# A change to a kernel

A Trainium2 kernel in Tile. Each change is traced through the code before it is run; then its result is given, and at the end why.

## The inputs

From the reference program:

~~~python
D_MODEL = 1024
BATCH = 1
SEQ = 1024
DEPTH = 1
N_META = 16
BLOCK = 128
WINDOW = 128
HEAD_DIM = 64
A_HEADS = D_MODEL // 256
A_V_DIM = 2 * HEAD_DIM
A_WIDTH = A_HEADS * A_V_DIM
B_HEADS = D_MODEL // 128
B_KV_HEADS = max(1, B_HEADS // 4)
B_GROUP = B_HEADS // B_KV_HEADS
B_WIDTH = B_HEADS * HEAD_DIM
D_FF = -(-8 * D_MODEL // (3 * 256)) * 256
EPS = 1e-6
QA_W = A_HEADS * 2 * HEAD_DIM
KA_W = A_HEADS * 2 * HEAD_DIM
VA_W = A_WIDTH
QB_W = B_WIDTH
KB_W = B_KV_HEADS * HEAD_DIM
VB_W = B_KV_HEADS * HEAD_DIM
GATE_W = D_MODEL
PROJ_W = QA_W + KA_W + VA_W + QB_W + KB_W + VB_W + 2 * GATE_W
kernel_name = "hybrid_diffattn_swa_gated_encoder"
_drawn_inputs = setup_inputs
def setup_inputs(seed: int = 0) -> dict:
    key = jax.random.key(seed)
    ks = jax.random.split(key, 20)
    def w(k, shape, fan_in):
        return jax.random.normal(k, shape, jnp.float32) * (fan_in ** -0.5)
    def gain(k, shape):
        return 1.0 + 0.02 * jax.random.normal(k, shape, jnp.float32)
    return {
        "x": jax.random.normal(ks[0], (BATCH, SEQ, D_MODEL), jnp.float32),
        "meta_tokens": jax.random.normal(ks[1], (N_META, D_MODEL), jnp.float32),
        "norm_mix": gain(ks[2], (DEPTH, D_MODEL)),
        "w_in": w(ks[3], (DEPTH, D_MODEL, PROJ_W), D_MODEL),
        "lambda_q1": 0.1 * jax.random.normal(ks[4], (DEPTH, HEAD_DIM), jnp.float32),
        "lambda_k1": 0.1 * jax.random.normal(ks[5], (DEPTH, HEAD_DIM), jnp.float32),
        "lambda_q2": 0.1 * jax.random.normal(ks[6], (DEPTH, HEAD_DIM), jnp.float32),
        "lambda_k2": 0.1 * jax.random.normal(ks[7], (DEPTH, HEAD_DIM), jnp.float32),
        "subln_gain": gain(ks[8], (DEPTH, A_V_DIM)),
        "sink_logits": 0.5 * jax.random.normal(ks[9], (DEPTH, B_HEADS), jnp.float32),
        "w_branch_a": w(ks[10], (DEPTH, A_WIDTH, D_MODEL), A_WIDTH),
        "w_branch_b": w(ks[11], (DEPTH, B_WIDTH, D_MODEL), B_WIDTH),
        "w_out": w(ks[12], (DEPTH, D_MODEL, D_MODEL), D_MODEL),
        "norm_ffn": gain(ks[13], (DEPTH, D_MODEL)),
        "w_ff_gate": w(ks[14], (DEPTH, D_MODEL, D_FF), D_MODEL),
        "w_ff_up": w(ks[15], (DEPTH, D_MODEL, D_FF), D_MODEL),
        "w_ff_down": w(ks[16], (DEPTH, D_FF, D_MODEL), D_FF),
        "norm_final": gain(ks[17], (D_MODEL,)),
    }
def setup_inputs(seed=0):
    import zlib
    import numpy as np
    out = dict(_drawn_inputs(seed))
    spreads = {}
    factors = {'norm_mix': 3.231,
     'lambda_k1': 3.904,
     'lambda_q2': 4.143,
     'subln_gain': 6.242,
     'sink_logits': 64.0,
     'norm_ffn': 3.974,
     'norm_final': 8.264}
    for name, (base, spread) in spreads.items():
        noise = np.random.default_rng([zlib.crc32(name.encode()), seed]).standard_normal(out[name].shape)
        drawn = base * np.exp(spread * noise) if base else spread * noise
        out[name] = __import__('jax').numpy.asarray(drawn.astype(out[name].dtype))
    for name, factor in factors.items():
        out[name] = (out[name] * factor).astype(out[name].dtype)
    return out
~~~

## The kernel

This version passes the check below. Parts that the changes do not touch are left out, as marked.

~~~python
from contextlib import ExitStack
from itertools import chain
import concourse.bass as bass
import concourse.tile as tile
from concourse import mybir
from concourse.masks import make_identity
from concourse._compat import with_exitstack
F32 = mybir.dt.float32
F32R = mybir.dt.float32r
BF16 = mybir.dt.bfloat16
I32 = mybir.dt.int32
AF = mybir.ActivationFunctionType
# ... lines 13 to 16 left out
P = 128
S = 1024
D = 1024
NM = 16
L = S + NM
DC = D // P
NT = S // P
HD = 64
AH = 4
BH = 8
BG = 2
FF = 2816
NF = FF // P
EPS = 1e-6
LAMBDA_INIT = 0.2
FAR = 1e32
SC = 5
N_WAIT = 3
PP2 = 2
COMBINE_POOL = (0, 1, 2, 3)
SLOTS = "sgsgsngsgsstntnt"
S_BUFS = (2, 2)
AT_BUFS = 2
G_BUFS = 2
GK_BUFS = 3
GR_BUFS = 5
# ... lines 43 to 49 stand in the diff
QK_BUFS = 3
W_BUFS = 2
X_BUFS = 2
T_LAG = 1
V_AT = 2
E_STEPS = 1
# ... lines 56 to 63 stand in the diff
SCHED = dict(schedule_with_timeline_sim=True)
C_QA, C_KA, C_VA, C_QB, C_KB, C_VB, C_GA, C_GB = 0, 512, 1024, 1536, 2048, 2176, 2304, 3328
@with_exitstack
def encoder_block(ctx: ExitStack, tc: tile.TileContext, x, meta, norm_mix, w_in, lq1, lk1, lq2, lk2,
                  subln, sink, w_ba, w_bb, w_o, norm_ffn, w_g, w_u, w_d, norm_final, out, dbg=None):
    nc = tc.nc
    x = x[0]
    out = out[0]
    w_in, w_ba, w_bb, w_o = w_in[0], w_ba[0], w_bb[0], w_o[0]
    w_g, w_u, w_d = w_g[0], w_u[0], w_d[0]
    def f32(ap):
        return ap.bitcast(F32)
    def pool(name, side="left", space=None, bufs=1):
        kw = {} if space is None else {"space": space}
        if space is not DRAM:
            kw["reuse_waits"] = "tile"
        cm = tc.tile_pool(name=name, bufs=bufs, side=side, **kw)
        p = cm.__enter__()
        return p, lambda: cm.__exit__(None, None, None)
# ... lines 83 to 85 left out
    def bank(p, tag, name, bufs):
        return p.tile([P, 512], F32, tag=tag, name=name, bufs=bufs)
    qa_d = [dram.tile([2, P, S], F32, name=f"qa_d{h}") for h in range(AH)]
    ka_d = [dram.tile([2, P, L], F32, name=f"ka_d{h}") for h in range(AH)]
    va_d = [dram.tile([P, 2, 9, P], F32, name=f"va_d{h}") for h in range(AH)]
    g_d = [dram.tile([P, S], F32, name=f"g_d{i}") for i in range(16)]
    ts_d = {p: dram.tile([P, 2, 4, 512], F32, name=f"ts_d{p}") for p in (5, 6, 7, 4)}
    ws_d = [dram.tile([P, 4, 4, P], F32, name=f"ws_d{k}") for k in range(8)]
    ya_d = [dram.tile([P, S], F32, name=f"ya_d{h}") for h in range(4)]
    yb_d = [dram.tile([2 * P, S], F32, name=f"yb_d{g}") for g in range(BG)]
# ... lines 96 to 101 left out
    def split(hi, lo, src, lo_eng):
        nc.scalar.activation(hi, src, AF.Copy)
        lo_eng.tensor_tensor(lo, src, f32(hi), ALU.subtract)
    def rstd_of(ss, n, parts, name):
        r = small.tile([P, 1], F32, tag="rstd", name=name)
        nc.gpsimd.tensor_scalar(r[:parts], ss, 1.0 / n, EPS, ALU.mult, ALU.add)
        nc.gpsimd.tensor_tensor(r[:parts], r[:parts], neg_half[:parts, 0:1], ALU.pow)
        return r
    def row(p, src, n, name):
        t = p.tile([P, n], F32, name=name, bufs=1)
        nc.sync.dma_start(t, src.broadcast_to([P, n]))
        return t
    def normed(p, src, parts, gain, name, tag="xn", bufs=2, on_pool=False):
        xn = p.tile([P, D], F32, tag=tag, name=f"xn_{name}", bufs=bufs)
        ss = small.tile([P, 1], F32, tag="ss", name=f"ss_{name}")
        nc.scalar.activation(xn[:parts], src, AF.Square, accum_out=ss[:parts])
        r = rstd_of(ss[:parts], D, parts, f"rstd_{name}")
        if on_pool:
            nc.gpsimd.tensor_scalar(xn[:parts], src, r[:parts], 1.0, ALU.mult, ALU.mult)
            nc.gpsimd.tensor_tensor(xn[:parts], xn[:parts], gain[:parts], ALU.mult)
        else:
            nc.vector.scalar_tensor_tensor(xn[:parts], src, r[:parts], gain[:parts], ALU.mult, ALU.mult)
        return xn
    def transposed(pp, xn, parts, hi, lo, at, name):
        for b in range(2):
            pt = pp(f"ptn_{name}_{b}").rearrange("p (c t) -> p c t", c=4)
            for c in range(4):
                k = 4 * b + c
                nc.tensor.transpose(pt[:, c, :parts], xn[:parts, k * P:(k + 1) * P], ident[:parts, :parts])
            h = hi[:, 4 * b:4 * b + 4, at:at + parts]
            nc.scalar.activation(h, pt[:, :, :parts], AF.Copy)
            nc.vector.tensor_tensor(lo[:, 4 * b:4 * b + 4, at:at + parts], pt[:, :, :parts], f32(h), ALU.subtract)
    acon, close_acon = pool("acon", "right")
    hpool, close_hpool = pool("hpool", "right")
    wpool, close_wpool = pool("wpool", "right")
    stage, close_stage = pool("stage", "right")
    psum2 = None
    psum1, close_psum1 = pool("psum1", space=PSUM)
    def pp_bank(name):
        return bank(psum1, "pp", name, 3 if psum1 is not psum2 else PP2)
    hT_hi = hpool.tile([P, DC, L], F32R, name="hT_hi")
    hT_lo = hpool.tile([P, DC, L], F32R, name="hT_lo")
# ... lines 144 to 149 left out
    def prep(col, name, p=None, lo_eng=None):
        w = wpool.tile([P, DC, P], F32, tag="w", name=f"w_{name}", bufs=2)
        if isinstance(col, tuple):
            for i, k in enumerate(col):
                nc.sync.dma_start(w[:, 4 * i:4 * i + 4], g_weights(k, 1, 0, P))
        else:
            nc.sync.dma_start(w, w_in[:, col:col + P].rearrange("(c p) n -> p c n", p=P))
        if p:
            both = p.tile([P, 2, DC, P], F32R, tag="k0", name=f"wb_{name}", bufs=1)
            wh, wl = both[:, 0], both[:, 1]
        else:
            wh = wpool.tile([P, DC, P], F32R, tag="wh", name=f"wh_{name}", bufs=W_BUFS)
            wl = wpool.tile([P, DC, P], F32R, tag="wl", name=f"wl_{name}", bufs=W_BUFS)
        split(wh, wl, w, lo_eng or nc.gpsimd)
        return wh, wl
# ... lines 165 to 173 left out
    def ensure(n):
        while order and len(prepped) < n:
            col = order.pop(0)
            prepped[col] = prep(col, f"c{col[0] if isinstance(col, tuple) else col}", lo_eng=nc.vector if col in on_vector else None)
    turning_v = []
    def project_steps(col, chunks, name, evac):
        wh, wl = prepped.pop(col)
        terms = [(wh, hT_hi), (wh, hT_lo), (wl, hT_hi)]
        for at, n in chunks:
            ps = pp_bank(f"pp_{name}_{at}")
            for c in range(DC):
                for i, (a, b) in enumerate(terms):
                    nc.tensor.matmul(ps[:, :n], a[:, c, :], b[:, c, at:at + n],
                                     start=(c == 0 and i == 0), stop=(c == DC - 1 and i == 2))
                if c == DC - 1:
                    evac(ps[:, :n], at, n)
                yield
    def project(col, chunks, name, evac):
        ensure(1)
        for i, _ in enumerate(project_steps(col, chunks, name, evac)):
            if i % DC == V_AT and turning_v:
                next(turning_v[0], None)
        ensure(W_BUFS - 1)
    def evac_split(scale, consume):
        def run(ps, at, n):
            st = stage.tile([P, 2, 512], F32R, tag="qk", name="qk_stage", bufs=QK_BUFS)
            hi, lo = st[:, 0, :n], st[:, 1, :n]
            if scale is None:
                nc.scalar.activation(hi, ps, AF.Copy)
                nc.vector.tensor_tensor(lo, ps, f32(hi), ALU.subtract)
            else:
                nc.scalar.activation(hi, ps, AF.Copy, scale=scale)
                nc.vector.scalar_tensor_tensor(lo, ps, scale, f32(hi), ALU.mult, ALU.subtract)
            consume(f32(st), at, n)
        return run
    def project_v(col, name, evac):
        vt = vtpool.tile([P, L + NM], F32, tag="vt", name=f"vt_{name}", bufs=1)
        project(col, K_CHUNKS, name, lambda ps, at, n: nc.scalar.copy(vt[:, at:at + n], ps))
        nc.vector.tensor_copy(vt[:, L:L + NM], vt[:, S:L])
        def turn():
            for b in range(3):
                nb = 4 if b < 2 else 1
                kp = P if b < 2 else 2 * NM
                pt = pp_bank(f"pv_{name}_{b}").rearrange("p (c t) -> p c t", c=4)
                for i in range(nb):
                    k = 4 * b + i
                    nc.tensor.transpose(pt[:kp, i, :], vt[:, k * P:k * P + kp], ident)
                evac(pt[:kp, :nb, :], 4 * b, nb, kp)
# ... lines 222 to 227 left out
    lowpool, close_low = pool("lowpool")
    for tag, size in (("k1", 2304), ("k0", 2080)):
        lowpool.tile([P, size], F32, tag=tag, name=f"{tag}_first", bufs=1)
    vtpool, close_vt = pool("vtpool")
    bpool, close_bpool = pool("bpool")
    kb = [(bpool if g else lowpool).tile([P, 2, NT, 144], F32R, tag=("k1", "kb")[g], name=f"kb{g}", bufs=1) for g in range(BG)]
# ... lines 234 to 238 left out
    def kb_consume(st, at, n):
        b0, nb = at // P, n // P
        for g in range(BG):
            rows = slice(64 * g, 64 * g + 64)
# ... lines 243 to 249 left out
    def vb_evac(pt, k0, nb, kp):
        for g in range(BG):
            src = pt[:, :, 64 * g:64 * g + 64]
# ... lines 253 to 272 left out
    def attend_b(g, t, qb):
        nm = f"{g}_{t}"
# ... lines 275 to 278 left out
        tb = tbx[:, j0:j0 + nb, :].rearrange("p j k -> p (j k)")
# ... lines 280 to 304 left out
        def finish():
            py = bank(psum1, "by", f"bpy_{nm}", 1)
            blocks = [(k, P, (k - b0) * 144) for k in range(b0, b1)] + [(8, P, (t - b0) * 144 + P)]
            for k, kp, o in blocks:
                pt = bank(psum1, "bt", f"bpt_{nm}_{k}", 2).rearrange("p (r t) -> p r t", r=4)
# ... lines 310 to 341 left out
        p, tag, bufs = (vtpool, "vt", 1) if i % 3 == 2 else (bpool, "bs", 2)
# ... lines 343 to 358 left out
    for _ in range(15):
# ... lines 360 to 371 left out
    for _ in range(7):
# ... lines 373 to 452 left out
    def token_sums(c):
        tt = nc.gpsimd.tensor_tensor
        def new(name):
            return tpool.tile([P, 512], F32, tag="ta", name=f"ta{name}_{c}", bufs=3)
        def part(hl, kh, half):
# ... lines 458 to 512 left out
    G_OUT = {2: (0, 0), 5: (1, 1), 3: (0, 1), 1: (0, 0), 6: (0, 1), 7: (1, 1), 4: (1, 0)}
# ... lines 514 to 519 left out
    def g_weights(k, kh, c0, cn):
        at = (C_GB, C_GA)[k // 4] + k % 4 * 256 + c0
        return w_in[kh * 512:kh * 512 + 512, at:at + cn].rearrange("(c p) n -> p c n", p=P)
    raw_s = {}
    def load_s(n):
        k, c = n // 2, n % 2 * 2
        raw = raw_s[n] = tpool.tile([P, 2, 2, 256], F32, tag="to", name=f"gw_{k}_{c}", bufs=2)
        for kh in range(2):
            nc.sync.dma_start(raw[:, kh], g_weights(k, kh, 0, 256)[:, c:c + 2])
    def weight_sums(n):
        k, c = n // 2, n % 2 * 2
        raw, tt = raw_s.pop(n), nc.gpsimd.tensor_tensor
        a11, a21, a12, a22 = (raw[:, i, :, j * P:j * P + P] for i in range(2) for j in range(2))
        out = [tpool.tile([P, 2, 2, P], F32, tag="ta", name=f"gs{j}_{k}_{c}", bufs=3) for j in range(2)]
        s1, s2, s3, s4 = (x[:, i] for x in out for i in range(2))
# ... lines 535 to 540 left out
    def g_place(p, k):
        row, half = G_OUT[p]
        return g_d[2 * k + row][:, half * 512:half * 512 + 512]
    def g_load(n, raw=None):
        p, k = order_g[n]
        if raw is None:
            raw = gpool.tile([P, 512], F32, tag="gr", name=f"gr{p}_{k}", bufs=GR_BUFS)
        raw = raw.rearrange("p (c n) -> p c n", n=P)
# ... lines 549 to 551 left out
    def g_split(n, op=None):
# ... lines 553 to 557 left out
        if p in (1, 6, 7):
            kept = g_kept[p, k] = gpool.tile([P, 512], F32, tag="gk", name=f"gk{p}_{k}", bufs=GK_BUFS)
# ... lines 560 to 624 left out
    for k in range(0, 6, 2):
        ensure(1)
        wh, wl = prepped.pop((k, k + 1))
# ... lines 628 to 669 left out
    gpool, close_gpool = pool("gpool", "right")
# ... lines 671 to 675 left out
    def load_w(raw, o, src):
        nc.sync.dma_start(raw.rearrange("p (c n) -> p c n", n=P), src[:, o * P:(o + 1) * P].rearrange("(c p) n -> p c n", p=P))
    def branch_w(p, o, src, nme, raw=None):
        if raw is None:
            raw = raw_tile(f"wbr{nme}_{o}")[:, 0:512]
            load_w(raw, o, src)
        w = raw.rearrange("p (c n) -> p c n", n=P)
        wh = p.tile([P, 2, 4, P], F32R, tag="wh", name=f"wbh{nme}_{o}", bufs=WB_BUFS)
        split(wh[:, 0], wh[:, 1], w, nc.vector if nme == "a" and o >= 4 else nc.gpsimd)
        return wh
    def branch_mm(ps, w, src, tk):
        for j in range(4):
            for n, (a, b) in enumerate(((0, 0), (0, 1), (1, 0))):
                nc.tensor.matmul(ps, w[:, a, j, :], src(j, b, tk),
                                 start=(j == 0 and n == 0), stop=(j == 3 and n == 2))
    def scores_a(h, t, ld, s):
        slope = 2.0 ** -(2 * (h + 1))
        qs, ks, _ = ld
        nm = f"{h}_{t}"
        mn = small.tile([P, 2, 4], F32, tag="amn", name=f"amn_{nm}")
        dn = small.tile([P, 2], F32, tag="adn", name=f"adn_{nm}")
        u0 = 896 - t * P
        for m in (1, 0):
            s[m] = s0s[t % 2] if m == 0 else apool2.tile([P, L], F32, tag="s1", name=f"as1_{nm}", bufs=S_BUFS[1])
            low = far_a
            for i, (k0, n) in enumerate(A_CHUNKS):
                ps = bank(psum2, "sc", f"aps_{nm}_{m}_{k0}", SC)
# ... lines 703 to 706 left out
                nc.vector.tensor_tensor_reduce(s[m][:, k0:k0 + n], ps[:, :n], far_by, slope, low,
                                               ALU.add, ALU.min, mn[:, m, i:i + 1])
# ... lines 709 to 717 left out
        nc.vector.scalar_tensor_tensor(s[0][:, 0:L], s[0][:, 0:L], dn[:, 0:1], s[1][:, 0:L], ALU.mult, ALU.add)
        nc.vector.tensor_copy(s[0][:, L:L + 2 * NM].rearrange("p (a k) -> p a k", a=2),
                              s[0][:, S:L].unsqueeze(1).broadcast_to([P, 2, NM]))
    def transpose_a(h, t, s, at_):
        i = t % 2
        for b in range(3):
            nb = 4 if b < 2 else 1
            kp = P
            pt = bank(psum2, "sc", f"apt_{h}_{t}_{b}", SC).rearrange("p (k t) -> p k t", k=4)
            for j in range(nb):
                k = 4 * b + j
                nc.tensor.transpose(pt[:kp, j, :], s[:, k * P:k * P + kp], ident)
            hi = at_[:kp, 4 * b:4 * b + nb, 0, i * P:(i + 1) * P]
            lo = at_[:, 4 * b:4 * b + nb, 1, i * P:(i + 1) * P] if b < 2 else hi[:NM]
            nc.scalar.activation(hi, pt[:kp, :nb], AF.Copy)
            nc.vector.tensor_tensor(lo, pt[:lo.shape[0], :nb], f32(hi)[:lo.shape[0]], ALU.subtract)
            yield
    def values_a(h, t, v, at_, py):
        cols = slice(t % 4 // 2 * 256, t % 4 // 2 * 256 + 256)
        for part in range(3):
            for k in range(3 * part, 3 * part + 3):
# ... lines 739 to 743 left out
    def normed_a(h, c, py):
        nm = f"{h}_{c}"
        ysq = apool2.tile([P, 512], F32, tag="ysq", name=f"ysq_{nm}", bufs=1)
        nc.scalar.activation(ysq, py, AF.Square)
        yg = apool2.tile([P, 512], F32, tag="yg", name=f"yg_{nm}", bufs=2)
        nc.scalar.activation(yg, py, AF.Copy, scale=gsub)
        yield
        pst = bank(psum2, "sc", f"apst_{nm}", SC)
        for i in range(4):
            nc.tensor.matmul(pst[:, i:i + 1], ysq[:, i * P:(i + 1) * P], ones, start=True, stop=True)
        f = small.tile([P, 4], F32, tag="af", name=f"af_{nm}", bufs=2)
        nc.vector.tensor_scalar(f, pst[:, 0:4], 1.0 / P, EPS, ALU.mult, ALU.add)
        nc.gpsimd.tensor_tensor(f, f, neg_half, ALU.pow)
        for _ in range(N_WAIT):
            yield
        pf = bank(psum2, "sc", f"apf_{nm}", SC)
        for i in range(4):
            nc.tensor.transpose(pf[:, i * P:(i + 1) * P], f[:, i:i + 1].broadcast_to([P, P]), ident)
# ... lines 762 to 773 left out
    def later(done):
        h, t, s, at_, v = done
        if t % 4 == 1:
            acc[0] = bank(psum2, "acc", f"apy_{h}_{t}", 1)
# ... lines 778 to 782 left out
    tiles, turning, tail = [], iter(()), []
    def step_tail():
        while tail and next(tail[0], True):
            tail.pop(0)
    for n in range(AH * NT + T_LAG):
        scoring, turning = iter(()), iter(())
        if n < AH * NT:
            h, t = divmod(n, NT)
# ... lines 791 to 794 left out
            if t % 2 == 0:
                at_ = apool3.tile([P, 9, 2, 256], F32R, tag="at", name=f"at{h}_{t}", bufs=AT_BUFS)
            s = [None, None]
            tiles.append((h, t, s, at_, ld[2]))
            scoring = scores_a(h, t, ld, s)
            if n == AH * NT - 1:
                yb_raw = [lowpool.tile([P, 2, S], F32, tag=f"k{m}", name=f"yb_raw{m}", bufs=1) for m in (1, 0)]
# ... lines 802 to 805 left out
        for what in SLOTS:
            if what == "s":
                next(scoring, None)
            elif what == "t":
                next(turning, None)
            elif what == "n":
# ... lines 812 to 814 left out
        for _ in scoring:
            pass
        if n == AH * NT - 1:
            for g in range(BG):
                nc.sync.dma_start(yb_raw[g], yb_d[g].rearrange("(j p) s -> p j s", p=P))
        for _ in turning:
            pass
        if n >= T_LAG and tiles[n - T_LAG][1] % 2:
            tail.append(later(tiles[n - T_LAG]))
    n_gates[0] += HOLD
    raw_w = []
    while tail:
        step_tail()
        fill(3)
        if g_done[0] == len(order_g) and not raw_w:
            raw_w += [gpool.tile([P, 512], F32, tag="gr", name=f"raw_w{o}", bufs=GR_BUFS) for o in range(2)]
            for o in range(2):
                load_w(raw_w[o], o, w_bb)
    order_pe.__exit__(None, None, None)
    close_apool3()
    close_apool2()
    close_apool()
# ... lines 837 to 843 stand in the diff
    close_psum2()
    close_gpool()
# ... lines 846 to 853 stand in the diff
    def op_tile(name):
# ... lines 855 to 866 stand in the diff
    for h in range(2):
        cols = slice(h * 512, h * 512 + 512)
        for j in range(4):
            split(yb_t[j][:, 0, cols], yb_t[j][:, 1, cols], yb_raw[j // 2][:, j % 2, cols], nc.vector)
    def yb(j, b, tk):
        return yb_t[j][:, b, tk]
    ya_t, raw_ya = {}, {}
    def load_ya(half):
        for i in range(2):
            raw_ya[half, i] = raw_tile(f"raw_ya{half}_{i}")
            for k in range(2):
                nc.sync.dma_start(raw_ya[half, i][:, k * 512:k * 512 + 512], ya_d[2 * i + k][:, half * 512:half * 512 + 512])
    def split_ya(half, j, p):
        ya_t[half, j] = p.tile([P, 2, 512], F32R, name=f"ya{half}_{j}")
        split(ya_t[half, j][:, 0], ya_t[half, j][:, 1], raw_ya[half, j // 2][:, j % 2 * 512:j % 2 * 512 + 512], nc.vector)
    def ya(j, b, tk):
        return ya_t[tk.start // 512, j][:, b]
    def gated(i, o, half, w, src):
        tk = slice(half * 512, half * 512 + 512)
        gt = ypool.tile([P, 512], F32, tag="gt", name=f"gt_{i}_{o}_{half}", bufs=GT_BUFS)
        nc.sync.dma_start(gt, g_d[8 * i + o][:, tk])
        nc.scalar.activation(gt, gt, AF.Sigmoid)
        ps = ps_bank(f"ppa_{o}_{half}_{i}")
        branch_mm(ps, w, src, tk)
        return gt, ps, tk
    order_pe = tc.manual_schedule(engines={mybir.EngineType.PE})
    order_pe.__enter__()
    for o in range(DC):
        w = first_w[o] if o < 2 else branch_w(ypool, o, w_bb, "b")
        for half in range(2):
# ... lines 897 to 944 stand in the diff
    first, rest, order_pm = (1, 2), (6, 5, 7, 3, 4), (1, 2, 6, 5, 7, 3, 4)
    N_EARLY = 3
    order_f = [(0, p, i) for p in first for i in range(2)]
    order_f += [(fp, p, i) for fp in range(1, N_EARLY) for i in range(2) for p in first]
    order_f += [(fp, p, i) for fp in range(N_EARLY) for p in rest for i in range(2)]
    order_f += [(fp, p, i) for fp in range(N_EARLY, NJ) for p in first + rest for i in range(2)]
    nf = len(order_f)
    steps = [("f", s) for s in order_f] + [("d", (p, j)) for p in order_pm for j in range(NJ)]
    a_d = {p: [dram.tile([P, 512], F32, name=f"aop_{p}_{j}") for j in range(NJ)] for p in order_pm}
    ops, prepared, used, loaded, freed = {}, [0], [0], [0], [0]
    def prepare(limit=OP_BUFS):
        while prepared[0] < len(steps):
            kind, s = steps[prepared[0]]
            need = 1 if kind == "f" else 2
            if used[0] + need > limit or (kind == "d" and prepared[0] >= nf + loaded[0]):
                break
            used[0] += need
            ops[kind, s] = weights(s[2], s[0], s[1]) if kind == "f" else ops_pm(*s)
            prepared[0] += 1
# ... lines 964 to 970 stand in the diff
            w = ahead.rearrange("p (c n) -> p c n", n=P)
            nc.sync.dma_start(w, src[:, fp * 256:fp * 256 + P].rearrange("(c p) n -> p c n", p=P))
            raws[i, fp, 0], raws[i, fp, 1] = w[:, 0:4], w[:, 4:8]
            return
        for kh in range(2):
            w = raw_tile(f"wf{i}_{fp}_{kh}").rearrange("p (c n) -> p c n", n=256)
            nc.sync.dma_start(w, src[kh * 512:kh * 512 + 512, fp * 256:fp * 256 + 256].rearrange("(c p) n -> p c n", p=P))
            raws[i, fp, kh] = w
    def weights(i, fp, p):
        if (p == 1 and fp) or (p == 6 and fp < N_EARLY):
            load_unit(i, fp, raw_tile(f"wf{i}_{fp}") if p == 1 and fp < N_EARLY else None)
        nm = f"{i}_{fp}_{p}"
        tt = nc.vector.tensor_tensor
        a11, a12 = (raws[i, fp, kh][:, :, 0:P] for kh in range(2))
# ... lines 985 to 991 stand in the diff
        elif p == 5:
            src = temps[i, fp]
        elif p == 3:
            tt(a12, a12, a11, ALU.subtract)
        op = op_tile(f"wop_{nm}").rearrange("p a (c n) -> p a c n", n=P)
        split(op[:, 0], op[:, 1], src, nc.gpsimd)
        return op
    wt, late, raws_d = {}, [], {}
    def load_d(p, j):
        ra = raws_d[p, j] = raw_tile(f"ra_{p}_{j}")
        def block(row, col, out):
            r = (2 * j + row) * P
            nc.sync.dma_start(out, w_d[r:r + P, col * 512:col * 512 + 512])
        nc.sync.dma_start(ra[:, 0:512], a_d[p][j])
        if p == 1:
            block(0, 0, ra[:, 512:])
            if wt:
                block(0, 1, wt["c"][:, j])
            else:
                missing.append(lambda: block(0, 1, wt["c"][:, j]))
        elif p == 2:
# ... lines 1013 to 1015 left out
    def ops_pm(p, j):
        nm = f"{p}_{j}"
        tt = nc.vector.tensor_tensor
        ra = raws_d.pop((p, j))
# ... lines 1020 to 1022 left out
        if p == 1:
            right = tmp
            later(lambda: tt(wt["a"][:, j], wt["c"][:, j], tmp, ALU.subtract))
        elif p == 2:
            right = wt["d"][:, j]
            later(lambda: tt(wt["e"][:, j], wt["b"][:, j], wt["a"][:, j], ALU.subtract))
        elif p == 6:
            right = wt["e"][:, j]
            later(lambda: tt(wt["d"][:, j], wt["d"][:, j], wt["e"][:, j], ALU.subtract))
        elif p == 5:
            right = wt["a"][:, j]
            later(lambda: tt(wt["c"][:, j], wt["b"][:, j], wt["c"][:, j], ALU.subtract))
        else:
            right = wt[{3: "b", 7: "c", 4: "d"}[p]][:, j]
        oa, ob = op_tile(f"oa_{nm}"), op_tile(f"ob_{nm}")
        split(oa[:, 0], oa[:, 1], left, nc.gpsimd if p in (7, 3, 4) else nc.vector)
        split(ob[:, 0], ob[:, 1], right, nc.vector)
        if p > 1:
            freed[0] += 1
        else:
            late.append(lambda: freed.__setitem__(0, freed[0] + 1))
        return oa, ob
    def four(t):
        return t.rearrange("p (c t) -> p c t", c=4)
    xns, sums_t, held = {}, {}, {}
    def norm_f(t):
        xn = raw_tile(f"xn_f{t}")
        ss = small.tile([P, 1], F32, tag="ss", name=f"ss_f{t}")
        nc.scalar.activation(xn, h2[t], AF.Square, accum_out=ss)
        r = rstd_of(ss, D, P, f"rstd_f{t}")
# ... lines 1053 to 1066 stand in the diff
            pts.append(pt)
            if b or not half:
                op = b22 if half else (b11, b21)[b]
                nc.scalar.activation(op[:, 0, :, cols], pt, AF.Copy)
                nc.vector.tensor_tensor(op[:, 1, :, cols], pt, f32(op[:, 0, :, cols]), ALU.subtract)
            if not half:
                nc.scalar.copy(four(kept[:, b * 512:b * 512 + 512]), pt)
# ... lines 1074 to 1080 stand in the diff
        nc.vector.tensor_tensor(t2, pts[1], t1, ALU.subtract)
# ... lines 1082 to 1119 stand in the diff
            split(t_ops[p][:, 0, :, cols], t_ops[p][:, 1, :, cols], sums_t[u][p], nc.gpsimd if p == 4 else nc.vector)
    st = {}
    def product_f(fp, p, i):
        op, b = ops.pop(("f", (fp, p, i))), b_ops[p]
        u = st.setdefault((i, fp), {})
# ... lines 1125 to 1131 stand in the diff
                nc.tensor.matmul(ps, op[:, x, c, :], b[:, y, c, :], start=(p in (1, 2, 5) and c == 0 and n == 0),
                                 stop=(p in (4, 2, 3) and c == 3 and n == 2), skip_group_check=True)
        g = st.setdefault(("c", fp), {})
        def result(key, src, other=None):
            if i == 0:
                c = g[key] = c_tile(f"c_{nm}_{key}")
                if other is not None:
                    nc.vector.tensor_tensor(c, src, other, ALU.add)
                    src = c
                nc.scalar.activation(c, src, AF.Silu)
            else:
                if other is not None:
                    nc.vector.tensor_tensor(other, src, other, ALU.add)
                    src = other
                nc.vector.tensor_tensor(g[key], g[key], src, ALU.mult)
        if p in (1, 5):
            u[p] = p_tile(f"p{p}_{nm}")
            nc.scalar.copy(u[p], ps)
        elif p == 6:
            u[p] = p_tile(f"u2_{nm}")
            nc.scalar.copy(u[p], ps)
        elif p == 2:
            result("11", ps, u[1])
        elif p == 7:
            result("22", ps, u[5])
        elif p == 3:
            result("12", ps, u[6])
        else:
            result("21", ps)
            if i:
                a11, a21, a12, a22 = g["11"], g["12"], g["21"], g["22"]
                nc.sync.dma_start(a_d[1][fp], a11)
                s1, s2, s3, s4 = (c_tile(f"as{k}_{fp}") for k in range(1, 5))
                nc.vector.tensor_tensor(s1, a21, a22, ALU.add)
                nc.sync.dma_start(a_d[4][fp], a22)
                nc.vector.tensor_tensor(s3, a11, a21, ALU.subtract)
                nc.sync.dma_start(a_d[7][fp], s3)
                nc.vector.tensor_tensor(s2, s1, a11, ALU.subtract)
                nc.sync.dma_start(a_d[5][fp], s1)
                nc.sync.dma_start(a_d[6][fp], s2)
                nc.vector.tensor_tensor(s4, a12, s2, ALU.subtract)
                nc.sync.dma_start(a_d[2][fp], a12)
                nc.sync.dma_start(a_d[3][fp], s4)
    AFTER = {0: 5, 2: 6, 4: 7}
    for n in range(nf):
        prepare()
        if n in AFTER:
            turn_f(AFTER[n])
            if n == 0:
                split_t(0)
# ... lines 1182 to 1198 stand in the diff
    wt.update({n: wtpool.tile([P, NJ, 512], F32, name=f"wd_{n}") for n in "abcde"})
    upool, close_u = pool("upool")
    nfin = upool.tile([P, D], F32, name="nfin")
    order_all = tc.manual_schedule()
    order_all.__enter__()
    for load in missing:
        load()
    sums, sets = {}, {}
    BANKS = {1: 1, 6: 1, 7: 1, 4: 1, 2: 2, 5: 5, 3: 5}
    TARGET = {1: (0, 0), 2: (0, 0), 6: (0, 1), 3: (0, 1), 5: (1, 1), 7: (1, 1), 4: (1, 0)}
    LOADS = {2: (0, 0, 0), 6: (4, 0, 1), 5: (4, 1, 1), 3: (4, 1, 0)}
    def product_d(p, j, us_):
        oa, ob = ops["d", (p, j)]
        if BANKS[p] not in sets:
            sets[BANKS[p]] = [ps_bank(f"pd_{p}_{u}") for u in range(4)]
        ps = sets[BANKS[p]]
        for u in us_:
            for k, (a, b) in enumerate(((0, 0), (0, 1), (1, 0))):
                nc.tensor.matmul(ps[u], oa[:, a, u * P:(u + 1) * P], ob[:, b, :],
                                 start=(p in (1, 2, 5) and j == 0 and k == 0),
                                 stop=(p in (2, 3, 4) and j == NJ - 1 and k == 2), skip_group_check=True)
    def evict(p, u):
        half, col = TARGET[p]
        t, cols = 4 * half + u, slice(col * 512, col * 512 + 512)
        nc.vector.tensor_tensor(y[:, t, cols], y[:, t, cols], sets[BANKS[p]][u], ALU.add)
        yield
        if p in (2, 3, 7, 4):
            if t not in sums:
                sums[t] = upool.tile([P, 2], F32, name=f"ss_o{t}")
            sq = upool.tile([P, 512], F32, tag="sq", name=f"sq_{t}_{col}", bufs=2)
            nc.scalar.activation(sq, y[:, t, cols], AF.Square, accum_out=sums[t][:, col:col + 1])
# ... lines 1230 to 1233 left out
        if p == 7:
            nc.vector.tensor_tensor(y[:, t, cols], y[:, t, cols], nfin[:, cols], ALU.mult)
            nc.vector.tensor_scalar(sums[t][:, 1:2], sums[t][:, 1:2], D * EPS, None, ALU.add)
# ... lines 1237 to 1239 left out
        o = upool.tile([P, D], F32, tag="o", name=f"o_{t}", bufs=2)
        r = small.tile([P, 1], F32, tag="rstd", name=f"rstd_o{t}")
        nc.vector.tensor_tensor(r, ss[:, 0:1], ss[:, 1:2], ALU.add)
        nc.vector.tensor_scalar(r, r, 1.0 / D, EPS, ALU.mult, ALU.add)
        nc.gpsimd.tensor_tensor(r, r, neg_half[:, 0:1], ALU.pow)
        yield
        for i in range(2):
            at = slice(i * 512, i * 512 + 512)
            nc.vector.scalar_tensor_tensor(o[:, at], y[:, t, at], r, nfin[:, at], ALU.mult, ALU.mult)
        yield
        nc.sync.dma_start(out[t * P:(t + 1) * P, :], o)
    def finish_last(t):
        ss = sums[t]
        r = small.tile([P, 1], F32, tag="rstd", name=f"rstd_o{t}")
        nc.gpsimd.tensor_scalar(r, ss[:, 0:1], ss[:, 1:2], 1.0 / D, ALU.add, ALU.mult)
        nc.gpsimd.tensor_tensor(r, r, neg_half[:, 0:1], ALU.pow)
        yield
        o = upool.tile([P, D], F32, tag="o", name=f"o_{t}", bufs=2)
# ... lines 1258 to 1266 left out
    for n in range(nf, len(steps)):
        p, j = steps[n][1]
        while late and n >= nf + 3:
            late.pop(0)()
        prepare()
        if p in LOADS:
            at, half, col = LOADS[p]
            if at <= j < at + 4:
                t, cols = 4 * half + j - at, slice(col * 512, col * 512 + 512)
                nc.sync.dma_start(y[:, t, cols], h2_d[t][:, cols])
        if (p, j) == (7, 0):
            nc.sync.dma_start(nfin, norm_final.rearrange("(o n) -> o n", o=1).broadcast_to([P, D]))
        if p == 4 and j >= NJ - STAGGER:
            if j == NJ - 1:
                while running:
                    advance_all()
                for u in range(4):
# ... lines 1284 to 1289 left out
                    running.append(new)
# ... lines 1291 to 1296 left out
        if pending and j >= (5 if p == 2 else 1):
            running.append(evict(*pending.pop(0)))
# ... lines 1299 to 1305 left out
_INS = ['x', 'meta_tokens', 'norm_mix', 'w_in', 'lambda_q1', 'lambda_k1', 'lambda_q2', 'lambda_k2',
        'subln_gain', 'sink_logits', 'w_branch_a', 'w_branch_b', 'w_out', 'norm_ffn', 'w_ff_gate',
        'w_ff_up', 'w_ff_down', 'norm_final']
_OUTS = [((1, 1024, 1024), 'float32')]
def kernel(**inputs):
# ... lines 1311 to 1317 left out
    for name in _INS:
        a = _np.ascontiguousarray(inputs[name])
        arrays[f"in_{name}_dram"] = a
        args.append(nc.dram_tensor(f"in_{name}_dram", a.shape, _mybir.dt.from_np(a.dtype), kind="ExternalInput").ap())
    for i, (shape, dtype) in enumerate(_OUTS):
        dt = _mybir.dt.from_np(_np.dtype(dtype))
        args.append(nc.dram_tensor(f"out_{i}_dram", shape, dt, kind="ExternalOutput").ap())
# ... lines 1325 to 1329 left out
~~~

## The check

Each version is built for the chip and then run in the instruction-level simulator with its race detector on. The run must end, and the outputs must be finite and agree with the reference within bounds. A version can fail by a data race, a semaphore race, a deadlock, NaN or inf, wrong values, a read of memory that it has not written, or a refusal by the build. The simulator fills memory that was never written with NaN and refuses most reads of bytes that still belong to an earlier tile. Tile gives a tile its slot at its first write; tiles of one tag take their slots in the order in which the code first writes them, while other ready work may be reordered; a deadlock over slots is found when the kernel is built.

## Change 1, to the kernel above

~~~diff
--- before.py
+++ after.py
@@ -43,7 +43,7 @@
 GO_BUFS = 4
 HOLD = 30
 GT_BUFS = 4
-WB_BUFS = 5
+WB_BUFS = 4
 G_HEAD = 10
 G_FIRST = 4
 G_LAST = 4
@@ -56,8 +56,6 @@
 OP_BUFS = 8
 RING_RAW = 5
 PAD = 96
-P_BUFS = 7
-S_TMP = 2
 C_BUFS = 8
 STAGGER = 3
 NJ = NF // 2
@@ -837,7 +835,7 @@
     close_vt()
     fill(1000)
     ypool, close_ypool = pool("ypool")
-    tb = [ypool.tile([P, 4, S], F32, name="tb"), *yb_raw]
+    tb = [ypool.tile([P, 4, S], F32, tag="tb", name="tb", bufs=1), *yb_raw]
     first_w = [branch_w(ypool, o, w_bb, "b", raw_w[o]) for o in range(2)]
     def tb_row(o, tk):
         return tb[0][:, o, tk] if o < 4 else tb[o // 2 - 1][:, o % 2, tk]
@@ -846,8 +844,12 @@
     close_hpool()
     close_acon()
     psum3, close_psum3 = pool("psum3", space=PSUM)
-    def ps_bank(name):
-        return bank(psum3, "bank", name, 8)
+    n_bank = [0]
+    def ps_bank(name, tag=None):
+        if tag is None:
+            tag = ("bankA", "bankB")[n_bank[0] % 2]
+            n_bank[0] += 1
+        return bank(psum3, tag, name, 4)
     pad, close_pad = pool("pad", "right")
     pad.tile([P, PAD // 4], F32, name="pad")
     ring, close_ring = pool("ring", "right")
@@ -855,12 +857,6 @@
         return ring.tile([P, 2, 512], F32R, tag="op", name=name, bufs=OP_BUFS)
     def raw_tile(name):
         return ring.tile([P, 1024], F32, tag="raw", name=name, bufs=RING_RAW)
-    wos = {}
-    def prep_wo(q, c):
-        w = raw_tile(f"wo_{q}_{c}")[:, 0:512]
-        nc.sync.dma_start(w, w_o[c * P:(c + 1) * P, q * 512:q * 512 + 512])
-        wos[q, c] = op_tile(f"woh_{q}_{c}")
-        split(wos[q, c][:, 0], wos[q, c][:, 1], w, nc.gpsimd)
     ya0pool, close_ya0 = pool("ya0pool")
     ybpool, close_yb = pool("ybpool")
     yb_t = [ybpool.tile([P, 2, S], F32R, name=f"yb{j}") for j in range(4)]
@@ -897,48 +893,107 @@
             gt, ps, tk = gated(0, o, half, w, yb)
             nc.vector.tensor_tensor(tb_row(o, tk), gt, ps, ALU.mult)
         if o in (1, 5):
-            load_ya(o // 4)
+            load_ya(1 - o // 4)
         if 2 <= o < 6:
-            split_ya(0, o - 2, ya0pool)
+            split_ya(1, o - 2, ya0pool)
     close_yb()
     yapool, close_ya = pool("yapool")
     for j in range(4):
-        split_ya(1, j, yapool)
-    mpool, close_mpool = pool("mpool", "right")
-    mT = mpool.tile([P, DC, 2, S], F32R, name="mT")
-    gffn = row(mpool, norm_ffn, D, "gffn")
-    first_f = [mpool.tile([P, 1024], F32, name=f"first_f{i}") for i in range(2)]
+        split_ya(0, j, yapool)
+    gpool2, close_gp = pool("gp", "right")
+    gp = gpool2.tile([P, 4096], F32, tag="gp", name="gp", bufs=1)
+    gffn = gp[:, 0:1024]
+    nc.sync.dma_start(gffn, norm_ffn.broadcast_to([P, D]))
+    s_f = [gp[:, 1024 + 512 * i:1536 + 512 * i] for i in range(4)]
+    first_f = [gp[:, 3072:4096], gp[:, 1024:2048]]
+    opool, close_ops = pool("ops", "right")
+    def half_op(p, tag, name):
+        return p.tile([P, 2, 4, 512], F32R, tag=tag, name=name, bufs=1)
+    OUT = (1, 5, 6, 3, 7, 2, 4)
+    m_ops = {1: half_op(opool, "oa", "mo1"), 5: half_op(opool, "ob", "mo5"), 3: half_op(opool, "oc", "mo3"), 6: half_op(opool, "od", "mo6")}
+    order_o = [(p, c) for p in OUT for c in range(4)]
+    wos, n_wo = {}, [0]
+    def wo_block(raw, at, row, col):
+        part = raw[:, at * 512:at * 512 + 512]
+        nc.sync.dma_start(part, w_o[row * P:row * P + P, col * 512:col * 512 + 512])
+        return part
+    def prep_wo():
+        if n_wo[0] == len(order_o):
+            return
+        p, c = order_o[n_wo[0]]
+        n_wo[0] += 1
+        tt = nc.vector.tensor_tensor
+        raw = raw_tile(f"wo_{p}_{c}")
+        if p in (1, 6):
+            src = wo_block(raw, 0, c, 0)
+        elif p in (3, 2):
+            src = wo_block(raw, 0, 4 + c, 0)
+        elif p == 5:
+            a, b = wo_block(raw, 0, c, 1), wo_block(raw, 1, 4 + c, 1)
+            src = s_f[c]
+            tt(src, a, b, ALU.add)
+        elif p == 7:
+            src, b = wo_block(raw, 0, c, 0), wo_block(raw, 1, c, 1)
+            tt(src, src, b, ALU.subtract)
+        else:
+            src = wo_block(raw, 0, 4 + c, 1)
+        if p == 6:
+            tt(s_f[c], s_f[c], src, ALU.subtract)
+            src = s_f[c]
+        elif p == 3:
+            tt(src, src, s_f[c], ALU.subtract)
+        wos[p, c] = op_tile(f"woh_{p}_{c}")
+        split(wos[p, c][:, 0], wos[p, c][:, 1], src, nc.gpsimd)
+    X, Y = slice(512, 1024), slice(0, 512)
+    def m_split(p, c, src):
+        split(m_ops[p][:, 0, c], m_ops[p][:, 1, c], src, nc.vector)
+    def m_sum(p, c):
+        tt = nc.vector.tensor_tensor
+        t, bx, b21 = tb_row(c, Y), tb_row(c, X), tb_row(4 + c, X)
+        if p == 5:
+            tt(t, t, bx, ALU.subtract)
+        elif p == 6:
+            tt(t, tb_row(4 + c, Y), t, ALU.subtract)
+        elif p == 7:
+            tt(bx, t, bx, ALU.subtract)
+            t = bx
+        else:
+            tt(b21, b21, t, ALU.subtract)
+            t = b21
+        m_split(p, c, t)
     ws_a = {}
-    order_a = [(o, h) for b in range(0, DC, 4) for h in range(2) for o in range(b, b + 4)]
+    order_a = [(o, half) for b, halves in ((0, (1, 0)), (4, (0, 1))) for half in halves for o in range(b, b + 4)]
     for n, (o, half) in enumerate(order_a):
         if o not in ws_a:
             ws_a[o] = branch_w(ypool, o, w_ba, "a")
+        if n == 12:
+            close_ya()
+            epool, close_e = pool("epool", "right")
+            m_ops[2] = half_op(epool, "oe", "mo2")
         gt, ps, tk = gated(1, o, half, ws_a[o], ya)
         nc.vector.tensor_tensor(gt, gt, ps, ALU.mult)
-        nc.gpsimd.tensor_tensor(gt, gt, tb_row(o, tk), ALU.add)
-        split(mT[:, o, 0, tk], mT[:, o, 1, tk], gt, nc.vector)
+        nc.gpsimd.tensor_tensor(tb_row(o, tk), tb_row(o, tk), gt, ALU.add)
+        if n // 4 == 1:
+            m_sum(5, o)
+        else:
+            m_split((1, None, 3, 2)[n // 4], o % 4, tb_row(o, tk))
         if n >= 8:
-            prep_wo(0, n - 8)
-    close_ya()
+            prep_wo()
     close_ya0()
-    close_ypool()
-    close_low()
-    bops, close_bops = pool("bops")
     h2pool, close_h2 = pool("h2pool")
-    def half_op(p, name):
-        return p.tile([P, 2, 4, 512], F32R, name=name)
     def h2_tile(name):
-        return h2pool.tile([P, D], F32, tag="h2", name=name, bufs=NT)
-    b11, b21, b22 = (half_op(bops, n) for n in ("b11", "b21", "b22"))
-    h2 = []
-    for t in range(NT):
-        h2.append(h2_tile(f"h2_{t}"))
+        return h2pool.tile([P, D], F32, tag="h2", name=name, bufs=4)
+    def wide_tile(name):
+        return ypool.tile([P, D], F32, tag="wh", name=name, bufs=WB_BUFS)
+    h2 = {}
+    for t in (4, 5, 6, 7, 0, 1, 2, 3):
+        h2[t] = (wide_tile if t >= 4 else h2_tile)(f"h2_{t}")
         nc.sync.dma_start(h2[t], x[t * P:(t + 1) * P, :])
     h2_d = [dram.tile([P, D], F32, name=f"h2_d{t}") for t in range(NT)]
-    def out_mm(ps, t, q, c):
+    def out_mm(ps, p, u, c):
         for n, (a, b) in enumerate(((0, 0), (0, 1), (1, 0))):
-            nc.tensor.matmul(ps, mT[:, c, a, t * P:(t + 1) * P], wos[q, c][:, b],
-                             start=(c == 0 and n == 0), stop=(c == DC - 1 and n == 2))
+            nc.tensor.matmul(ps, m_ops[p][:, a, c, u * P:(u + 1) * P], wos[p, c][:, b], start=(p in (1, 5, 2) and c == 0 and n == 0),
+                             stop=(p in (3, 2, 4) and c == 3 and n == 2), skip_group_check=True)
     def out_add(ps, t, q):
         cols = slice(q * 512, q * 512 + 512)
         nc.vector.tensor_tensor(h2[t][:, cols], h2[t][:, cols], ps, ALU.add)
@@ -964,7 +1019,7 @@
         while prepared[0] >= nf and loaded[0] < min(len(steps) - nf, freed[0] + RING_RAW):
             load_d(*steps[nf + loaded[0]][1])
             loaded[0] += 1
-    raws, temps, spools = {}, {}, []
+    raws, temps = {}, {}
     def load_unit(i, fp, ahead=None):
         src = (w_g, w_u)[i]
         if ahead is not None:
@@ -985,7 +1040,7 @@
         a21, a22 = (raws[i, fp, kh][:, :, P:256] for kh in range(2)) if p not in first else (None, None)
         src = {1: a11, 2: a12, 6: a11, 7: a21, 3: a12, 4: a22}.get(p)
         if p == 6:
-            s1 = temps[i, fp] = spools[0].tile([P, 4, P], F32, tag="s", name=f"s1_{nm}", bufs=S_TMP)
+            s1 = temps[i, fp] = ypool.tile([P, 4, P], F32, tag="wh", name=f"s1_{nm}", bufs=WB_BUFS)
             tt(s1, a21, a22, ALU.add)
             tt(a21, a11, a21, ALU.subtract)
             tt(a11, s1, a11, ALU.subtract)
@@ -1053,14 +1108,14 @@
         nc.vector.scalar_tensor_tensor(xn, h2[t], r, gffn, ALU.mult, ALU.mult)
         nc.sync.dma_start(h2_d[t], h2[t])
         xns[t] = xn
-    def turn_f(t):
+    def turn_f(t, tags=(None, None)):
         xn = xns.pop(t)
         half, u = divmod(t, 4)
         cols = slice(u * P, u * P + P)
         pts = []
         kept = None if half else h2_tile(f"kept_{u}")
         for b in range(2):
-            pt = four(ps_bank(f"ptn_f{t}_{b}"))
+            pt = four(ps_bank(f"ptn_f{t}_{b}", tags[b]))
             for c in range(4):
                 k = 4 * b + c
                 nc.tensor.transpose(pt[:, c, :], xn[:, k * P:(k + 1) * P], ident)
@@ -1074,7 +1129,7 @@
         if not half:
             held[u] = kept
             return
-        kept, more = held.pop(u), h2_tile(f"ts_{u}")
+        kept, more = held.pop(u), wide_tile(f"ts_{u}")
         left, low = four(kept[:, 0:512]), four(kept[:, 512:])
         t1, t2 = four(more[:, 0:512]), four(more[:, 512:])
         nc.vector.tensor_tensor(t1, pts[0], left, ALU.subtract)
@@ -1082,38 +1137,68 @@
         nc.vector.tensor_tensor(left, t2, left, ALU.subtract)
         nc.vector.tensor_tensor(low, low, t2, ALU.subtract)
         sums_t[u] = {5: t1, 6: t2, 7: left, 4: low}
-    for i in range(2):
-        load_unit(i, 0, first_f[i])
-    for q, g in ((0, 0), (0, 1), (1, 0)):
-        pss = [ps_bank(f"po_{q}_{t}") for t in range(4 * g, 4 * g + 4)]
-        for c in range(DC):
-            for i in range(4):
-                out_mm(pss[i], 4 * g + i, q, c)
-            if (q, g) == (0, 1):
-                prep_wo(1, c)
-        for i in range(4):
-            out_add(pss[i], 4 * g + i, q)
-            if q:
-                norm_f(i)
-    for t in range(4, NT):
-        ps = ps_bank(f"po_1_{t}")
-        for c in range(DC):
-            out_mm(ps, t, 1, c)
-        out_add(ps, t, 1)
-        norm_f(t)
-        for k in {4: (0,), 5: (1, 2), 6: (3, 4), 7: ()}[t]:
-            turn_f(k)
+    xb = [ps_bank(f"po_x{u}", "bankB") for u in range(4)]
+    yb_ = [ps_bank(f"po_y{u}", "bankA") for u in range(4)]
+    for p in (1, 5, 6, 3, 7):
+        pss = yb_ if p in (5, 3) else xb
+        for c in range(4):
+            for u in range(4):
+                out_mm(pss[u], p, u, c)
+            prep_wo()
+            if p == 1:
+                m_sum(6, c)
+        for u in range(4):
+            if p == 1:
+                out_add(xb[u], 4 + u, 0)
+            elif p == 5:
+                out_add(yb_[u], u, 1)
+            elif p == 6:
+                out_add(xb[u], u, 0)
+            elif p == 3:
+                out_add(yb_[u], u, 0)
+            else:
+                out_add(xb[u], u, 1)
+                norm_f(u)
+        if p == 1:
+            m_ops[7] = half_op(opool, "oa", "mo7")
+            for c in range(4):
+                m_sum(7, c)
+        elif p == 5:
+            m_ops[4] = half_op(opool, "ob", "mo4")
+            for c in range(4):
+                m_sum(4, c)
+        elif p == 6:
+            b21 = half_op(opool, "od", "b21")
+        elif p == 3:
+            b11 = half_op(opool, "oc", "b11")
+            for i in range(2):
+                load_unit(i, 0, first_f[i])
+    b22 = half_op(opool, "oa", "b22")
+    def second(p, u):
+        ps = ps_bank(f"po_z{u}", "bankA") if p == 2 else xb[u]
+        for c in range(4):
+            out_mm(ps, p, u, c)
+        out_add(ps, 4 + u, 0 if p == 2 else 1)
+        if p == 4:
+            norm_f(4 + u)
+    for p, u, k in ((2, 0, None), (2, 1, None), (2, 2, 0), (2, 3, None), (4, 0, 1), (4, 1, 2), (4, 2, 3), (4, 3, 4)):
+        second(p, u)
+        if k is not None:
+            turn_f(k, ("bankA", "bankA"))
     prepare(2 * 2)
-    close_mpool()
-    topool, close_topool = pool("topool", "right")
-    t_ops = {p: half_op(topool, f"t_{p}") for p in (5, 6, 7, 4)}
+    t_ops = {5: half_op(opool, "ob", "t_5"), 6: half_op(epool, "oe", "t_6"), 7: half_op(ypool, "tb", "t_7"), 4: half_op(gpool2, "gp", "t_4")}
     b_ops = {1: b11, 2: b21, 3: b22, **t_ops}
-    pcopy, close_pcopy = pool("pcopy", "right")
     cpools = []
+    n_copy, copies = [0], [None]
     def p_tile(name):
-        return pcopy.tile([P, 512], F32, tag="pc", name=name, bufs=P_BUFS)
+        i = n_copy[0] % 4
+        if i == 0:
+            m = n_copy[0] // 4 % 2
+            copies[0] = lowpool.tile([P, 4, 512], F32, tag=f"k{m}", name=f"copies_{name}", bufs=1)
+        n_copy[0] += 1
+        return copies[0][:, i]
     def c_tile(name):
-        return cpools[0].tile([P, 512], F32, tag="c", name=name, bufs=C_BUFS) if cpools else p_tile(name)
+        return cpools[0].tile([P, 512], F32, tag="c", name=name, bufs=C_BUFS) if cpools else ypool.tile([P, 512], F32, tag="gt", name=name, bufs=GT_BUFS)
     def split_t(u):
         cols = slice(u * P, u * P + P)
         for p in (6, 5, 7, 4):
@@ -1125,7 +1210,7 @@
         nm = f"{i}_{fp}"
         which = {1: "b1", 6: "b1", 7: "b1", 4: "b1", 2: "b2", 5: "b3", 3: "b3"}[p]
         if p in (1, 2, 5):
-            u[which] = ps_bank(f"pg_{nm}_{p}")
+            u[which] = ps_bank(f"pg_{nm}_{p}", ("bankA", "bankB")[i])
         ps = u[which]
         for c in range(4):
             for n, (x, y) in enumerate(((0, 0), (0, 1), (1, 0))):
@@ -1182,17 +1267,16 @@
             split_t(AFTER[n] - 4)
             if AFTER[n] == NT - 1:
                 close_h2()
-                sp, close_spool = pool("spool")
-                spools.append(sp)
                 cp, close_cpool = pool("cpool")
                 cpools.append(cp)
         product_f(*steps[n][1])
         used[0] -= 1
     close_cpool()
-    close_spool()
-    close_pcopy()
-    close_topool()
-    close_bops()
+    close_ypool()
+    close_low()
+    close_e()
+    close_ops()
+    close_gp()
     ypool, close_y = pool("ypool2")
     y = ypool.tile([P, NT, D], F32, name="y")
     wtpool, close_wt = pool("wtpool")
~~~

### Trace

1. Hunks in order.
- `WB_BUFS` 5→4 (ypool tag "wh"); `P_BUFS` and `S_TMP` removed.
- `tb` gets tag "tb", bufs=1.
- `ps_bank` splits psum3 into "bankA" and "bankB", 4 banks each.
- Old `prep_wo` removed.
- ya halves swapped: half 1 in ya0pool, half 0 in yapool.
- mpool replaced by `gp` (gffn, s_f, first_f), opool tags oa/ob/oc/od, epool "oe"; new `prep_wo`, `m_sum`, `m_split`; new `order_a`; ypool and lowpool stay open.
- h2[4..7] on "wh", h2[0..3] on "h2" (4 slots); `out_mm` becomes a seven-product scheme.
- `s1` moves to "wh".
- `turn_f` takes bank tags; `ts_u` moves to "wh".
- New out-projection loop; t_ops reuse ob/oe/tb/gp; `p_tile` uses k0/k1; early `c_tile` uses "gt".
- `pg` banks are A for i=0, B for i=1; close order changed.

2. ya. o=1 loads half 1, split at o=2..5. o=5 loads half 0, split after `close_yb`. `order_a` is o0-3 h1, o0-3 h0, o4-7 h0, o4-7 h1. `close_ya()` at n=12 follows the last half-0 read at n=11. At most four `ws_a` tiles are live, and o=4 takes its slot after n=4 has read `ws_a[0]`, so four slots suffice.

3. Algebra. With m_c = `tb_row(c, ·)`, write a = rows 0-3 X, b = rows 0-3 Y, d = rows 4-7 Y, e = rows 4-7 X.
- Left operands: M1=a, M5=b−a, M3=d, M2=e, M6=d−b+a, M7=M6−a=d−b, M4=e−M6.
- `m_sum(7)` and `m_sum(4)` both read t=M6, written by `m_sum(6)` during p==1, which comes before them.
- Right operands, with A=w[c,0], B=w[c,1], C=w[4+c,0], E=w[4+c,1]: W1=A, W5=B+E, W6=B+E−A, W3=C−W6, W7=A−B, W2=C, W4=E.
- `prep_wo(3)` reads `s_f[c]` after `prep_wo(6)` rewrote it, as the order 1,5,6,3 requires.

4. Targets.
- (X, col 0) = P1+P2 = aA+eC, as required.
- (Y, col 0) gets xb = P1+P6 and yb = P5+P3. With S=B+E: aA+(d−b+a)(S−A)+(b−a)S+dC−d(S−A) = aA+bA−aA+dC = bA+dC.
- (Y, col 1) gets P5 and P1+P6+P7. A terms: a−(d−b+a)+(d−b) = 0. B terms: (b−a)+(d−b+a)−(d−b) = b. E terms: d. The result is bB+dE.
- (X, col 1) = P1+P6+P7+P4. A terms 0; B terms a; E terms M6+e−M6 = e. Correct.
- Tokens: X is tiles 4+u and Y is tiles u, matching `out_add`. `norm_f(u)` follows the last add into each tile.

5. PSUM accumulation. `start` is set on p 1, 5 and 2 only, each into its own bank. Mid-group reads of xb and yb_ are synchronised reads, which the Trainium skill, "PSUM — Partial Sum Buffer", allows.

6. Bank slots, out phase. B holds xb until `second(4,u)`. A holds yb_ until the adds of p=3.
- z0, z1, z2 take A slots, then `turn_f(0)` needs two more.
- z0 is freed by its `out_add`, which waits only on earlier matmuls.
- `turn_f(5)` at n=0 takes one A and one B, by which time xb is released. No cycle.

7. Bank slots, FFN. Each i holds b1 from p=1 until p=4.
- Early order gives b1 for fp 0,1,2, three banks per tag, and b2 uses the fourth briefly.
- At n=4 `turn_f(7)` meets A holding b1(0,0) and B holding b1(1,0), so room remains.
- In `rest`, b3 of fp 0 takes the fourth slot at p=5 and frees it at p=3; p=4 frees b1. Both tags stay within four.

8. op and raw rings. Eight `prep_wo` calls in order_a and 20 in the loop make 28. Each loop call follows the matmuls that free one op slot.
- `wos` for 2 and 4 hold all eight slots until `second(2,3)`, and `prepare(4)` comes after that.
- `xn_f0..3` hold four of five raw slots. `load_unit(i,0,first_f[i])` uses gp, not the ring.
- The raw tiles for p=4 are allocated during p=7, before `norm_f(u)`. Their op slots free as p=7's c-matmuls finish.
- xn4 takes the fifth slot, and `turn_f(0)` frees one earlier. The ring turns.

9. gp regions.
- `first_f[1]` overlays `s_f[0..1]`. It is loaded after p==3. The last s_f reads, `prep_wo(6)` and `prep_wo(3)`, were issued during p=1 and p=5, and the tile is the same.
- `t_4` on tag "gp" is first written in `split_t(0)` at n=0. It needs gp released: gffn (last read `norm_f(7)`) and first_f.
- `prepare(2*2)` issues the four fp=0 `weights` that read first_f before this. They need op slots from `wos[2,·]`, which are freed earlier.
- For fp=0, p=6, `load_unit(i, 0, None)` reloads into raw tiles, so gp is not read again. This closes.

10. Opool tags.
- mo7 waits for P1's matmuls, while `out_add` and `m_sum(6)` do not depend on mo7.
- b11 ("oc") and b21 ("od") are first written in `turn_f(0)`, after P3 and P6.
- b22 ("oa") is first written at `turn_f(4)`, after P7.
- t_5 follows `second(4,3)`, and t_6 follows P2. t_7 follows the last `m_sum(4)`.
- Sizes are 16 KiB in each case, equal to tb and gp.

11. "h2" and "wh" slots.
- `kept_u` takes the slot of h2[u], released by `norm_f(u)` and its store.
- `ts_0` in `turn_f(4)` needs h2[4] released, which `norm_f(4)` did earlier. ts_1..3 follow h2[5..7] likewise.
- Could `s1` get a "wh" slot ahead of `ts_3`? The first p=6 step has index 12, with OP_BUFS=8 look-ahead, so it is prepared at n=5, after `turn_f(7)` and `split_t(3)` at n=4.
- s1 lives until p=5, two steps on, so four slots are enough.

12. `p_tile` groups of four.
- Copies 0-3 are u1(0,0), u1(1,0), u1(0,1), u1(1,1) on k0.
- Copies 4-5 are u1 of fp 2 and 6-7 are u6 of fp 0, on k1.
- Copies 8-9, u5 of fp 0, need k0, whose reads ended at p=2.
- Copies 10-11 are u6 of fp 1. Copy 12, u5(0,1), needs k1, last read at fp0 p=3, earlier.
- Copies 14-15 are u6 of fp 2. Copy 16 needs k0, last read at fp1 p=3.
- In steady state a fp makes six copies in the order u1,u1,u6,u6,u5,u5. Copies 18-19 (u1, fp 3) share k0 with 16-17. Copies 20-23 are on k1. Copy 24 needs k0, last read at fp3 p=2.
- Copies 24-27 are on k0, and 28 needs k1, last read at fp3 p=3. Copy 32, u6 of fp 5, needs k0, last read at fp4 p=3. No wait points forward.
- Size is 2048 words, within 2080 and 2304. yb_raw released these slots after `m_sum(4)`.

13. `c_tile` before cpool exists. Only g["11"] of fp 0 (n=2) lands on "gt", since cpool opens at n=4. It is held until fp0 p=4 with no competitor. The cpool count is no larger than before.

14. Space. h2pool drops 16 KiB. mT (64 KiB) and bops (48 KiB) give way to gp, opool and epool (96 KiB). ypool and lowpool stay longer, while topool (64 KiB) and pcopy vanish. The total cannot be formed, as the allocator's bounds are left out. Left-side closes are nested: cpool, ypool, lowpool. Right-side closes run e, ops, gp.

15. Weighing. The algebra, slots and banks all close. The riskiest access is `t_4` taking gp's slot while first_f lives there; `prepare(2 * 2)` closes it. Space and rounding from the added subtractions remain the open risks. The forecast is a pass.

Verdict before the run: it passes the check (chance of passing: 72 in 100).

### Result

The version passed the check. It also gave the right result on a Trainium2 chip.

## Why change 1 passed

A near version deadlocked:

~~~text
DeadlockException: Deadlock detected!
Tile pg_1_2_1_9160 (needed by I-9161, InstMatmult from kernel.py::1218) is waiting for a slot of tag 'bankA' of pool 'psum3' (bufs=4); all of that tag's slots are held by pg_0_0_1_8906, pg_0_1_1_9036, pg_0_2_1_9123, pg_1_1_1_9088.
Tile wop_0_0_3_9175 (needed by I-9176, InstActivation from kernel.py::102) is waiting for a slot of tag 'op' of pool 'ring' (bufs=8); all of that tag's slots are held by wop_0_0_5_9102, wop_0_0_6_9058, wop_0_0_7_9138, wop_1_0_5_9120, wop_1_0_6_9085, wop_1_0_7_9157, wop_1_2_1_8986, wop_1_2_2_9004.
[cut]
~~~

From that version to this one:

~~~diff
--- before.py
+++ after.py
@@ -57,5 +57,4 @@
 RING_RAW = 5
 PAD = 96
-S_TMP = 2
 C_BUFS = 8
 STAGGER = 3
@@ -1110,5 +1109,5 @@
         nc.sync.dma_start(h2_d[t], h2[t])
         xns[t] = xn
-    def turn_f(t):
+    def turn_f(t, tags=(None, None)):
         xn = xns.pop(t)
         half, u = divmod(t, 4)
@@ -1117,5 +1116,5 @@
         kept = None if half else h2_tile(f"kept_{u}")
         for b in range(2):
-            pt = four(ps_bank(f"ptn_f{t}_{b}", "bankA"))
+            pt = four(ps_bank(f"ptn_f{t}_{b}", tags[b]))
             for c in range(4):
                 k = 4 * b + c
@@ -1186,5 +1185,5 @@
         second(p, u)
         if k is not None:
-            turn_f(k)
+            turn_f(k, ("bankA", "bankA"))
     prepare(2 * 2)
     t_ops = {5: half_op(opool, "ob", "t_5"), 6: half_op(epool, "oe", "t_6"), 7: half_op(ypool, "tb", "t_7"), 4: half_op(gpool2, "gp", "t_4")}
@@ -1212,5 +1211,5 @@
         which = {1: "b1", 6: "b1", 7: "b1", 4: "b1", 2: "b2", 5: "b3", 3: "b3"}[p]
         if p in (1, 2, 5):
-            u[which] = ps_bank(f"pg_{nm}_{p}")
+            u[which] = ps_bank(f"pg_{nm}_{p}", ("bankA", "bankB")[i])
         ps = u[which]
         for c in range(4):
~~~

The tightest place is PSUM in the feed-forward phase. In `product_f` the bank `b1` opens at p=1 and is last read at p=4. `order_f` runs p=1 for fp 0, 1, 2 and both i before any p=4, so six `b1` banks are live together. The old kernel had one tag of eight banks; the change has two tags of four.

The line that keeps it right is `ps_bank(f"pg_{nm}_{p}", ("bankA", "bankB")[i])`. Each tag holds three `b1`, and the fourth slot serves `b2`, then `b3`.

The near version let `n_bank` alternate. The p=1 and p=2 steps then run A, B, A, B for fp 0. For fp 1 and 2 the order is p=1, p=2 per i, so every p=1 lands on A. That gives `pg_0_0_1`, `pg_0_1_1`, `pg_1_1_1` and `pg_0_2_1` on bankA, the four holders in the message, and `pg_1_2_1` is a fifth. The holders are freed only at p=4, later in `order_f` and likely fixed behind it by `order_pe`, whose exit is not printed. The `op` wait likely follows, as `wop_1_2_1` holds a slot until that matmul runs.

The rule comes from the code and the message: tiles live together under one tag must fit its `bufs`. Tile found the cycle while building, so no program resulted.

The trace in hindsight. Step 7 decided it: three `b1` banks per tag, with the fourth slot for `b2` and then `b3`.

Step 15 ranked `t_4` on "gp" as the riskiest access, while the near version broke on the `pg` bank tags. The trace never counted the untagged `pd` banks of `product_d`: `sets[1]` and `sets[2]` each put two banks on each tag, and `sets[5]` waits for the `evict` of p=2. Step 14 rested on allocator bounds that are not printed. The result settles the two doubts left open: the build found space, and the added subtractions stayed within bounds, on the chip as well.

To carry over. When one PSUM tag is split into smaller tags, count for each new tag the accumulation banks live at once along the real step order. An alternating counter can put every long-lived bank on one tag when long and short allocations alternate.
